# Conditioned transformer block: forget-gate attention, convolution mixer and convolutional gated feed-forward

A Trainium2 kernel in Tile, and a series of changes to it. Each change is traced through the code, then its result is given.

The kernel normalizes and modulates 2048 rows of 1024 features, projects them with high/low split products on TensorE, and leaves attention operands and convolution results in DRAM tiles. Attention walks 8 heads in rounds of `s`, where generators for scores, weights, transposes and values advance together, and `store` writes each head pair's result to `m_at`. `mixed()` multiplies `m_at` and `m_cv` by `w_out` in 64 steps, adds the residual in `kept` and stores the rows to `x1_sc`; `norm2`, `up` and `down` then do the second norm and the gated feed-forward network. ScalarE and VectorE split operands and empty PSUM, and DMAs move the tiles. The framework orders accesses by the program order of readers and writers of each tile, and `K` pins chosen instructions to that order.

## The inputs

The reference program's inputs, by name, type and shape:

~~~text
x: float32 [1, 2048, 1024]
c: float32 [1, 1024]
w_ada: float32 [1, 1024, 6144]
b_ada: float32 [1, 6144]
norm1_g: float32 [1, 1024]
w_in: float32 [1, 1024, 3080]
b_forget: float32 [1, 8]
q_norm_g: float32 [1, 64]
k_norm_g: float32 [1, 64]
conv_mix_w: float32 [1, 3, 512]
w_out: float32 [1, 1024, 1024]
norm2_g: float32 [1, 1024]
w_up: float32 [1, 1024, 5632]
ffn_conv_w: float32 [1, 3, 5632]
w_down: float32 [1, 2816, 1024]
~~~

## The kernel

This version passes the check below. Parts that the changes do not touch are left out, as marked.

~~~python
from contextlib import ExitStack
from itertools import chain
import concourse.bass as bass
import concourse.tile as tile
from concourse import mybir
from concourse.masks import make_identity
from concourse._compat import with_exitstack
F32 = mybir.dt.float32
F32R = mybir.dt.float32r
F16 = mybir.dt.float16
BF16 = mybir.dt.bfloat16
I32 = mybir.dt.int32
AF = mybir.ActivationFunctionType
ALU = mybir.AluOpType
AX = mybir.AxisListType
PSUM = bass.MemoryType.PSUM
DRAM = bass.MemoryType.DRAM
P = 128
S = 2048
D = 1024
H = 8
DH = 64
AW = 512
CD = 512
DFF = 2816
NT = S // P
KD = D // P
NPAIR = DFF // P
EPS = 1e-6
NEG = -1.0e38
LN_PS = 9.704060527839234
WU = (NT + 1) * P
WB = 9
LEAD = 1
GROUP = 2
MID = 7
HS = 1.0
LINES = 528
NTEMP = 7
# ... lines 40 to 59 left out
):
    nc = tc.nc
    V, A, G, T = nc.vector, nc.scalar, nc.gpsimd, nc.tensor
# ... lines 63 to 65 left out
    const = ctx.enter_context(tc.tile_pool(name="const", bufs=1))
    edge = ctx.enter_context(tc.tile_pool(name="edge", bufs=1, side="right"))
    edge.tile([P, 120], F32, name="edge")
    dram = ctx.enter_context(tc.tile_pool(name="dram", bufs=1, space=DRAM))
    q_hi = dram.tile([P, 4, S], F16, name="q_hi")
    q_lo = dram.tile([P, 4, S], F16, name="q_lo")
    k_hi = dram.tile([P, 4, S], F16, name="k_hi")
    k_lo = dram.tile([P, 4, S], F16, name="k_lo")
    v_sc = dram.tile([S, AW], F32, name="v_sc")
    v16_sc = dram.tile([4, S, 2, P], F16, name="v16_sc")
    nf_sc = dram.tile([H, S], F32, name="nf_sc")
    m_at = [dram.tile([P, S], F32, name=f"m_at{i}") for i in range(4)]
    m_cv = [dram.tile([P, S], F32, name=f"m_cv{i}") for i in range(4)]
    x1_sc = [dram.tile([P, D], F32, name=f"x1_sc{i}") for i in range(NT)]
    y_sc = [dram.tile([P, S], F32, name=f"y_sc{i}") for i in range(NPAIR)]
    ident = const.tile([P, P], F32, name="ident")
    make_identity(nc, ident)
    ident_b = const.tile([P, P], BF16, name="ident_b")
    V.tensor_copy(ident_b, ident)
    ones = const.tile([P, P], F32, name="ones")
    V.memset(ones, 1.0)
    maskb = const.tile([P, P], BF16, name="maskb")
    V.memset(maskb, 0.0)
    G.affine_select(out=maskb, in_=maskb, pattern=[[-1, P]], compare_op=ALU.is_ge, fill=NEG, base=0, channel_multiplier=1)
    cst = const.tile([P, P], F32, name="cst")
    g2n = const.tile([P, KD], F32, name="g2n")
    fcw = const.tile([P, 132], F32, name="fcw")
    a1 = const.tile([P, KD], F32, name="a1")
    sh1 = const.tile([P, KD], F32, name="sh1")
    a2 = const.tile([P, KD], F32, name="a2")
    sh2 = const.tile([P, KD], F32, name="sh2")
    cact = const.tile([P, KD], F32, name="cact")
    gq = const.tile([P, 2], F32, name="gq")
    qk = cst[:, 96:102]
    rg = cst[:, 104:112]
    gates = const.tile([P, 2 * D], F32, name="gates")
    halo = const.tile([P, 2 * NPAIR, 2], F32, name="halo")
    G.memset(halo, 0.0)
    bf_b = const.tile([P, H], F32, name="bf_b")
    fg = const.tile([P, H, NT], F32, name="fg")
    vmax = const.tile([P, NT], F32, name="vmax")
    vs = const.tile([P, 1], F32, name="vs")
    vi = const.tile([P, 1], F32, name="vi")
    def rsqrt_steps(pool, v, n, tag):
        b = pool.tile([P, 16], I32, tag=tag + "b", name=tag + "b")[:, 0:n]
        y = pool.tile([P, 16], F32, tag=tag + "y", name=tag + "y")[:, 0:n]
        t = pool.tile([P, 16], F32, tag=tag + "t", name=tag + "t")[:, 0:n]
        yield V.tensor_scalar(b, v.bitcast(I32), 1, None, op0=ALU.logical_shift_right)
        yield V.tensor_scalar(y.bitcast(I32), b, -1.0, 1597463007.0, op0=ALU.mult, op1=ALU.add)
        yield V.tensor_scalar(v, v, -0.5, None, op0=ALU.mult)
        for it in range(3):
            yield V.tensor_tensor(t, y, y, op=ALU.mult)
            yield V.tensor_tensor(t, t, v, op=ALU.mult)
            yield V.scalar_tensor_tensor(v if it == 2 else y, t, 1.5, y, op0=ALU.add, op1=ALU.mult)
    def rsqrt(*args):
        for _ in rsqrt_steps(*args):
            pass
    def pool_copy(dst, src):
        G.tensor_scalar(dst, src, 1.0, 0.0, op0=ALU.mult, op1=ALU.add)
    K = tc.keep_in_program_order
    def mm3(acc, ah, al, bh, bl, first, last, pin=True):
        for a, b, st, sp in ((ah, bh, first, False), (ah, bl, False, False), (al, bh, False, last)):
            ins = T.matmul(acc, lhsT=a, rhs=b, start=st, stop=sp)
            if pin:
                K(ins)
    st = ExitStack()
    end = ctx.enter_context(ExitStack())
    with ExitStack() as ph:
        hap = tc.tile_pool(name="ha", bufs=1, side="right")
        ha = hap.__enter__()
        wpool = ph.enter_context(tc.tile_pool(name="wpool", bufs=8))
        ps_t = ph.enter_context(tc.tile_pool(name="ps_t", bufs=2, space=PSUM))
        ps_m = ph.enter_context(tc.tile_pool(name="ps_m", bufs=6, space=PSUM))
        h_hi = [[None] * 4 for _ in range(KD)]
        h_lo = [[None] * 4 for _ in range(KD)]
        def alloc_h(pool, chunks):
            for k in range(KD):
                for i in chunks:
                    h_hi[k][i] = pool.tile([P, 512], F32R, name=f"hh{k}_{i}")
                    h_lo[k][i] = pool.tile([P, 512], F32R, name=f"hl{k}_{i}")
        alloc_h(ha, (0, 1))
        def w_slice(src, shape):
            raw = wpool.tile(shape, F32, tag="wr", name="wr", bufs=4)
            nc.sync.dma_start(raw, src)
            return w_split(raw, shape)
        def w_split(raw, shape, eng=V):
            hi, lo = [
                wpool.tile([P, LINES], F32R, tag=t, name=t)[:, 0 : AW + H] if shape[1] == AW + H else wpool.tile(shape, F32R, tag=t, name=t)
                for t in ("wh", "wl")
            ]
            A.activation(hi, raw, AF.Copy)
            eng.tensor_tensor(lo, raw, hi.bitcast(F32), op=ALU.subtract)
            return hi, lo
        with ExitStack() as pa:
            ap = pa.enter_context(tc.tile_pool(name="ap", bufs=1, side="right"))
            wap = tc.tile_pool(name="wap", bufs=4)
            wap_pool = wap.__enter__()
            sm = ap.tile([P, P], F32, name="sm")
            sm2 = ap.tile([P, P], F32, name="sm2")
            sm3 = ap.tile([P, P], F32, name="sm3")
# ... lines 166 to 172 left out
            def load_x(ch):
                for i in range(4 * ch, 4 * ch + 4):
                    x_t.append((wap_pool if ch == 1 else ap).tile([P, D], F32, tag="x", name="x_t", bufs=4))
                    nc.sync.dma_start(x_t[i], x[i * P : (i + 1) * P, :])
            load_x(0)
            pt = ps_t.tile([P, 512], F32, tag="tr", name="pt")
# ... lines 179 to 181 left out
            ce = ap.tile([P, KD], F32, name="ce")
# ... lines 183 to 186 left out
            bg = ap.tile([P, KD], F32, name="bg")
            V.scalar_tensor_tensor(bg, cst[:, KD : 2 * KD], 1.0, cst[:, 48:56], op0=ALU.add, op1=ALU.mult)
            wv = []
            def modulation(j, other=()):
                other = iter(other)
                pmod = ps_t.tile([P, 512], F32, tag="tr", name="pmod")
                wa = wap_pool.tile([P, KD, 2 * P], F32, tag="wa", name="wa")
# ... lines 194 to 198 left out
                raw = wap_pool.tile([P, LINES], F32, tag="wvr", name="wvr", bufs=4)[:, 0 : AW + H]
                nc.sync.dma_start(raw, w_in[j * P : (j + 1) * P, 2 * AW : 3 * AW + H])
                acc = [wap_pool.tile([P, 2 * P], F32, tag=f"mo{e}", name="acc", bufs=2) for e in range(2)]
# ... lines 202 to 224 left out
            def normalize(ch):
                ss = ap.tile([P, 16], F32, tag="ss", name="ss", bufs=2)[:, 0:4]
                for t in range(4):
                    i = ch * 4 + t
                    junk = ap.tile([P, D], BF16, tag="junk", name="junk")
# ... lines 230 to 238 left out
            def transpose_in(ch, k):
                pt = ps_t.tile([P, 512], F32, tag="tr", name="pt")
                for t in range(4):
                    K(T.transpose(pt[:, t * P : (t + 1) * P], x_t[ch * 4 + t][:, k * P : (k + 1) * P], ident))
                hf32 = ap.tile([P, 512], F32, tag="hf", name="hf32", bufs=2)
# ... lines 244 to 249 left out
            def value_products(pv, ch, t, k):
                ah, al = h_hi[k][ch][:, t * P : (t + 1) * P], h_lo[k][ch][:, t * P : (t + 1) * P]
                for n in range(2):
                    bh, bl = wv[k][0][:, n * 260 : (n + 1) * 260], wv[k][1][:, n * 260 : (n + 1) * 260]
                    mm3(pv[n][:, 0:260], ah, al, bh, bl, k == 0, k == KD - 1)
            def pin(norms):
                for ins in norms:
                    K(ins)
            early = [[ps_m.tile([P, 512], F32, tag="mm", name="pv") for _ in range(2)] for _ in range(3)]
# ... lines 259 to 283 left out
            for ch in range(4):
                if ch == 1:
                    wap.__exit__(None, None, None)
                    alloc_h(ph.enter_context(tc.tile_pool(name="hb", bufs=1)), (2, 3))
# ... lines 288 to 291 left out
                for t in range(4):
# ... lines 293 to 297 left out
                    else:
                        pv = [ps_m.tile([P, 512], F32, tag="mm", name="pv") for _ in range(2)]
# ... lines 300 to 308 left out
                    if ch:
                        vt = ap.tile([P, AW], F32, tag="vt", name="vt", bufs=1)
                    else:
                        vt = wap_pool.tile([P, AW], F32, tag="wvr", name="vt", bufs=4)
# ... lines 313 to 317 left out
            pt = ps_t.tile([P, 512], F32, tag="tr", name="pt")
# ... lines 319 to 326 left out
        bp = ph.enter_context(tc.tile_pool(name="bp", bufs=2))
        n = [P, P]
        f2 = fg.rearrange("p h t -> p (h t)")
        e_ = bp.tile(n, F32, tag="e_", name="e_", bufs=1)
        s_ = bp.tile(n, F32, tag="s_", name="s_", bufs=1)
        p_ = bp.tile(n, F32, tag="p_", name="p_", bufs=1)
# ... lines 333 to 345 left out
        tri = bp.tile(n, F32, tag="p_", name="tri", bufs=1)
        G.affine_select(out=tri, in_=ones, pattern=[[1, P]], compare_op=ALU.is_ge, fill=0.0, base=0, channel_multiplier=-1)
        blk = bp.tile([P, H, NT], F32, tag="s_", name="blk", bufs=1)
# ... lines 349 to 359 left out
        cum = bp.tile(n, F32, tag="e_", name="cum", bufs=1)
        def running_sum():
            pc = ps_t.tile([P, 512], F32, tag="tr", name="pc")
            K(T.matmul(pc[:, 0:P], lhsT=f2, rhs=tri, start=True, stop=True))
            V.tensor_copy(cum, pc[:, 0:P])
        def running_offset():
            po = ps_t.tile([P, 512], F32, tag="tr", name="po")
            K(T.matmul(po[:, 0:1], lhsT=blk.rearrange("p h t -> p (h t)"), rhs=cum[:, P - 1 : P], start=True, stop=True))
            off = bp.tile([P, 1], F32, name="off", bufs=1)
            V.tensor_copy(off, po[:, 0:1])
            V.tensor_scalar(cum, cum, off, -1.0, op0=ALU.add, op1=ALU.mult)
            V.tensor_scalar(cum, cum, qk[:, 3:4], None, op0=ALU.mult)
            nc.scalar.dma_start(nf_sc.rearrange("h (t k) -> (h t) k", k=P), cum)
        gm = bp.tile([2, 2], F32, name="gm", bufs=1)
        def largest_gains():
            pt = ps_t.tile([P, 512], F32, tag="tr", name="pt")
            K(T.transpose(pt[0:2, 0:P], gq, ident))
            V.tensor_reduce(gm[:, 0:1], pt[0:2, 0:P], axis=AX.X, op=ALU.max, apply_absolute_value=True)
            V.tensor_scalar(gm, ident[0:2, 0:2], gm[:, 0:1], 8.0, op0=ALU.mult, op1=ALU.mult)
        def gain_scales():
            pt = ps_t.tile([P, 512], F32, tag="tr", name="pt")
# ... lines 381 to 391 left out
        vr = bp.tile([1, 1], F32, name="vr", bufs=1)
        def largest_value():
            vm = bp.tile([P, 1], F32, name="vm", bufs=1)
            V.tensor_reduce(vm, vmax, axis=AX.X, op=ALU.max)
            pt = ps_t.tile([P, 512], F32, tag="tr", name="pt")
            K(T.transpose(pt[0:1, 0:P], vm, ident))
            V.tensor_reduce(vr, pt[0:1, 0:P], axis=AX.X, op=ALU.max)
        def value_scale():
            pt = ps_t.tile([P, 512], F32, tag="tr", name="pt")
            K(T.matmul(pt[:, 0:1], lhsT=ones[0:1, :], rhs=vr, start=True, stop=True))
            V.tensor_scalar(vs, pt[:, 0:1], 1.0e-30, None, op0=ALU.max)
            V.tensor_scalar(vs.bitcast(I32), vs.bitcast(I32), 0x7F800000, None, op0=ALU.bitwise_and)
            V.reciprocal(vs, vs)
            V.tensor_scalar(vs.bitcast(I32), vs.bitcast(I32), 0x7F800000, None, op0=ALU.bitwise_and)
            V.tensor_scalar(vs, vs, 16384.0, None, op0=ALU.mult)
            V.reciprocal(vi, vs)
        def value_tile(i):
            vt = bp.tile([P, AW], F32, tag="tf", name="vt")
            nc.sync.dma_start(vt, v_sc[i * P : (i + 1) * P, :])
            def split():
                vo = bp.tile([P, H, P], F16, tag="th", name="vo")
                v3 = vt.rearrange("p (h d) -> p h d", d=DH)
                A.activation(vo[:, :, 0:DH], v3, AF.Copy, scale=vs)
                V.scalar_tensor_tensor(vo[:, :, DH:P], v3, vs, vo[:, :, 0:DH], op0=ALU.mult, op1=ALU.subtract)
                nc.sync.dma_start(
                    v16_sc[:, i * P : (i + 1) * P, :, :].rearrange("r p a d -> p r a d"),
                    vo.rearrange("p (r a) d -> p r a d", a=2),
                )
            return split
        splits = []
        def value_tiles(i):
            if splits:
                splits.pop()()
            if i < NT:
                splits.append(value_tile(i))
        def project(col, gain, dst_hi, dst_lo, hooks, lull):
            w = [w_slice(w_in[k * P : (k + 1) * P, col : col + AW], [P, AW]) for k in range(KD)]
            def finish(i, qn):
                pt = ps_t.tile([P, 512], F32, tag="tr", name="pt")
# ... lines 431 to 434 left out
                tf = bp.tile([P, 512], F32, tag="tf", name="tf")
                th = bp.tile([P, 512], F16, tag="th", name="th")
                tl = bp.tile([P, 512], F16, tag="tl", name="tl")
# ... lines 438 to 443 left out
            for i in range(NT):
                ch, t = divmod(i, 4)
                acc = ps_m.tile([P, 512], F32, tag="mm", name="acc")
# ... lines 447 to 454 left out
                sq = bp.tile([P, 512], F32, tag="z", name="sq")
                A.activation(sq, acc, AF.Square)
                r = bp.tile([P, 16], F32, tag="r", name="r")[:, 0:H]
# ... lines 458 to 460 left out
                qn = bp.tile([P, H, DH], F32, tag="qn", name="qn")
# ... lines 462 to 469 left out
            def finish_last():
                finish(*normed.pop(0))
                if col == 0 and not normed:
                    value_tiles(NT)
            return finish_last
        def modulate(m):
            col, q = ((3, 0), (4, 1), (2, 2), (5, 3))[m // 4][0] * D, m % 4
            acc = bp.tile([P, 256], F32, tag="mo", name="mo", bufs=2)
            for k in range(KD):
                wm = bp.tile([P, 256], F32, tag="wm", name="wm")
# ... lines 480 to 484 left out
            def columns():
                pm = ps_t.tile([P, 512], F32, tag="tr", name="pm")
                for u in range(2):
                    K(T.matmul(
                        pm[:, u : u + 1], lhsT=acc[:, u * P : (u + 1) * P], rhs=ones[:, 0:1], start=True, stop=True
                    ))
                j = q * 2
                if col == 3 * D:
                    V.tensor_tensor(sh2[:, j : j + 2], pm[:, 0:2], cst[:, 24 + j : 26 + j], op=ALU.add)
                else:
                    V.scalar_tensor_tensor(
                        a2[:, j : j + 2], pm[:, 0:2], 1.0, cst[:, 32 + j : 34 + j], op0=ALU.add, op1=ALU.add
                    )
                    V.tensor_tensor(a2[:, j : j + 2], a2[:, j : j + 2], g2n[:, j : j + 2], op=ALU.mult)
            def rows():
                o = (0 if col == 2 * D else D) + q * 256
                pm = ps_t.tile([P, 512], F32, tag="tr", name="pm")
                K(T.matmul(pm[:, 0:256], lhsT=ones, rhs=acc, start=True, stop=True))
                V.tensor_tensor(gates[:, o : o + 256], pm[:, 0:256], gates[:, o : o + 256], op=ALU.add)
            return columns if col in (3 * D, 4 * D) else rows
        pieces = []
        def piece():
            if pieces:
                pieces.pop(0)()
            if taken[1] < 16:
                pieces.append(modulate(taken[1]))
                taken[1] += 1
        taken = [0, 0]
        l1 = bp.tile([P, 88], F32, name="l1", bufs=1)
        up_tiles, seen = [], [0]
        def magnitudes():
            while up_tiles:
                n, t = up_tiles.pop(0)
                K(A.activation(t, t, AF.Abs, accum_out=l1[:, n : n + 1]))
                seen[0] = n + 1
            for n in range(seen[0], min(seen[0] + 1, 88)):
                t = bp.tile([P, 512], F32, tag="wx", name="wx", bufs=1)
                k, i = divmod(n, 11)
                K(nc.sync.dma_start(t, w_up[k * P : (k + 1) * P, i * 512 : (i + 1) * 512]))
                up_tiles.append((n, t))
        def up_scales():
            m = bp.tile([P, 2], F32, name="m", bufs=1)
            t, u = [bp.tile([P, KD], F32, tag=n, name="abs", bufs=1) for n in ("p_", "s_")]
# ... lines 528 to 534 left out
            pt = ps_t.tile([P, 512], F32, tag="tr", name="pt")
# ... lines 536 to 539 left out
            pt = ps_t.tile([P, 512], F32, tag="tr", name="pt")
# ... lines 541 to 555 left out
        def load_head(h):
# ... lines 557 to 560 left out
            for tag, srcs in (("kh", (k_hi,)), ("qs", (q_hi, q_lo)), ("kl", (k_lo,))):
                t = sp.tile([P, S], F16, tag=tag, name=tag)
                for n, src in enumerate(srcs):
                    load(t[n * DH : (n + 1) * DH, :], src[r0:r1, pr, :])
                tiles.append(t)
            t = sp.tile([P, S], F32, tag="nf", name="nf")
            load(t, nf_sc[h].partition_broadcast(P))
            for k in (tiles[0], tiles[2]):
                steps.append(lambda k=k: K(G.tensor_scalar(k[DH:P, :], k[0:DH, :], 1.0, 0.0, op0=ALU.mult, op1=ALU.add)))
            return (*tiles, t), steps
        for j in range(4):
            w = {}
            for name, col in (("x", 3 * AW + H), ("c", 3 * AW + H + 2 * CD), ("b", 3 * AW + H + CD)):
                w[name] = [
                    w_slice(
                        w_in[hf * 512 : (hf + 1) * 512, col + j * P : col + (j + 1) * P].rearrange("(k p) n -> p k n", p=P),
                        [P, 4, P],
                    )
                    for hf in range(2)
                ]
            zp = None
            for ch in range(4):
                if j == 3 and ch == 2:
                    hap.__exit__(None, None, None)
                    sp = st.enter_context(tc.tile_pool(name="sp", bufs=2, side="right"))
# ... lines 586 to 589 left out
                for name in ("x", "c", "b"):
                    pr[name] = ps_m.tile([P, 512], F32, tag="mm", name="pr")
                    for k in range(KD):
                        wh, wl = w[name][k // 4]
                        mm3(pr[name], wh[:, k % 4, :], wl[:, k % 4, :], h_hi[k][ch], h_lo[k][ch], k == 0, k == KD - 1)
                        if (j, ch, k) == (0, 0, MID) and name in "xc":
                            last_q()
                    if j < 3 or (ch, name) == (0, "x"):
                        magnitudes()
                z = bp.tile([P, LINES], F32, tag="z", name="z")[:, 0:514]
                if ch == 0:
                    G.memset(z[:, 0:2], 0.0)
                else:
                    G.tensor_copy(z[:, 0:2], zp[:, 512:514])
                A.activation(z[:, 2:514], pr["x"], AF.Copy)
                V.tensor_tensor(z[:, 2:514], z[:, 2:514], pr["c"], op=ALU.mult)
                zp = z
                if j or ch:
                    piece()
                if (j, ch) == (3, 0):
                    scales = up_scales()
                elif j == 3:
                    next(scales)
                bt = bp.tile([P, 512], F32, tag="qn", name="bt")
                A.activation(bt, pr["b"], AF.Copy)
                y = bp.tile([P, 512], F32, tag="tf", name="y")
                cw = [cst[:, 72 + 4 * m + j : 73 + 4 * m + j] for m in range(3)]
# ... lines 617 to 622 left out
    fb = end.enter_context(tc.tile_pool(name="fb", bufs=1))
    rim = fb.tile([P, 32], F32, name="rim")
    sums, om, osc, oinv = rim[:, 0:16], rim[:, 16:18], rim[:, 18:20], rim[:, 20:21]
    def raw_tile():
        return fq.tile([P, 1024], F32, tag="raw", name="raw", bufs=4)
    def pair_tiles():
        return (
            fq.tile([P, 1024], F32R, tag="hi", name="hi", bufs=4),
            fq.tile([P, 1024], F32R, tag="lo", name="lo", bufs=4),
        )
    def halves(tiles):
        return [[t[:, n * 512 : (n + 1) * 512] for t in tiles] for n in range(2)]
    order = (4, 5, 6, 7, 0, 1, 2, 3)
    wo, kept, src, wp, mp = {}, {}, {}, {}, {}
    def load_out(n):
        hf, k = n // 8, order[n % 8]
        n0 = hf * 512
        wo[k, hf] = t = fb.tile([P, 512], F32, tag=f"wo{k}{hf}", name="wo")
        K(nc.sync.dma_start(t, w_out[k * P : (k + 1) * P, n0 : n0 + 512]))
        if n == 0:
            wo["junk"] = fb.tile([P, 1024], BF16, tag="src7", name="junk")
# ... lines 644 to 647 left out
    def out_scales(pool):
# ... lines 649 to 653 left out
        pt = pool.tile([P, 512], F32, tag="x", name="pt")
# ... lines 655 to 658 left out
        pt = pool.tile([P, 512], F32, tag="x", name="pt")
        K(T.matmul(pt[:, 0:2], lhsT=ones[0:2, :], rhs=gm, start=True, stop=True))
        bits = osc.bitcast(I32)
        K(V.tensor_scalar(osc, pt[:, 0:2], 2.0**-40, 2.0**60, op0=ALU.max, op1=ALU.min))
        K(V.tensor_scalar(bits, bits, 0x7F800000, None, op0=ALU.bitwise_and))
        K(V.reciprocal(osc, osc))
# ... lines 665 to 669 left out
    def load_mixed(Q, i):
        k, cols = order[i], slice(Q * 512, (Q + 1) * 512)
        src[Q, k] = fb.tile([P, 512], F32, tag=f"src{i}", name="src")
        K(nc.sync.dma_start(src[Q, k], m_at[k][:, cols] if k < 4 else m_cv[k - 4][:, cols]))
    def scaled_pair(tile, raw, scale):
        hi, lo = tile[:, 0:512], tile[:, 512:1024]
        K(A.activation(hi, raw, AF.Copy, scale=scale))
        K(V.scalar_tensor_tensor(lo, raw, scale, hi, op0=ALU.mult, op1=ALU.subtract))
        return hi, lo
    def prepare(Q, hf, i):
        k = order[i]
        if Q == 0:
            if i % 2 == 0:
                wp["two"] = fq.tile([P, 2048], F16, tag=("hi", "lo")[hf], name="wp", bufs=4)
            n0 = i % 2 * 1024
            wp[k, hf] = scaled_pair(wp["two"][:, n0 : n0 + 1024], wo[k, hf], osc[:, 1:2])
        if hf == 0:
            mp[Q, k] = scaled_pair(fb.tile([P, 1024], F16, tag=f"wo{k}{Q % 2}", name="mp"), src[Q, k], osc[:, 0:1])
            if Q < 3:
                load_mixed(Q + 1, i)
    def mixed():
        todo = [(Q, hf, i) for Q in range(4) for hf in range(2) for i in range(8)]
        ready = 0
        for n, (Q, hf, i) in enumerate(todo):
            n0, k = hf * 512, order[i]
            rows = [slice((Q * 4 + t) * P, (Q * 4 + t + 1) * P) for t in range(4)]
            while ready < min(n + 3, 64):
                prepare(*todo[ready])
                ready += 1
            if hf == 0 and i == 2:
                kept[Q] = [wide_temp()[:, 0:D] if Q == 1 else raw_tile() for _ in range(4)]
                for xp, r in zip(kept[Q], rows):
                    K(nc.sync.dma_start(xp, x[r, :]))
            if i == 0:
                acc = [ps_d.tile([P, 512], F32, tag="d", name="acc") for _ in range(4)]
            if i != 6:
                for t in range(4):
                    for e in (i,) if i < 7 else (6, 7):
                        a, b = [m[:, t * P : (t + 1) * P] for m in mp[Q, order[e]]]
                        mm3(acc[t], a, b, *wp[order[e], hf], e == 0, e == 7)
            if i == 7:
                for t in range(4):
                    xp = kept[Q][t][:, n0 : n0 + 512]
                    K(V.scalar_tensor_tensor(xp, acc[t], oinv, xp, op0=ALU.mult, op1=ALU.add))
                    if hf:
                        G.dma_start(x1_sc[Q * 4 + t], kept[Q][t])
            yield
    with ExitStack() as ph:
        cs = ph.enter_context(tc.tile_pool(name="cs", bufs=6))
        cp = ph.enter_context(tc.tile_pool(name="cp", bufs=2))
        ps_s = st.enter_context(tc.tile_pool(name="ps_s", bufs=4, space=PSUM, side="right"))
        ps_x = ph.enter_context(tc.tile_pool(name="ps_x", bufs=3, space=PSUM))
        ps_o = ph.enter_context(tc.tile_pool(name="ps_o", bufs=1, space=PSUM))
        def load_values(pr):
            v16 = cp.tile([P, NT, 2, P], F16, tag="v16", name="v16")
            nc.sync.dma_start(v16, v16_sc[pr].rearrange("(t p) a d -> p t a d", p=P))
            return v16
        v16 = [load_values(0)]
        ring = ps_o.tile([P, 512], F32, name="po").rearrange("p (a b d) -> p a b d", b=2, d=DH)
# ... lines 729 to 731 left out
        for h in range(H):
            for u in range(NT // 2):
                rows = [], []
                for p, i in enumerate((NT - 1 - u, u)):
                    w = (i + 1) * P
                    for c0 in range(0, w, 512):
                        rows[p].append((h, u, p, i, c0, min(w - c0, 512), c0 + 512 >= w))
                for n in range(4):
                    chunks += [r[n] for r in rows if n < len(r)]
        products = []
        def product(g):
            if len(products) > g:
                return
            while len(products) < min(g + GROUP, len(chunks)):
# ... lines 746 to 748 left out
                ps = ps_s.tile([P, 512], F32, tag="s", name="ps")
# ... lines 750 to 755 left out
        def scores(un):
            nf = heads[un["h"]][3]
            un["s"] = s_t = cs.tile([P, WU], F32, tag="s", name="s_t", bufs=3)
            mx = cs.tile([P, 4, 4], F32, tag="mx", name="mx")[:, 0:2, :]
            un["l"] = cs.tile([P, 2], F32, tag="l", name="l", bufs=12)
# ... lines 761 to 779 left out
        def weights(un):
            s_t = un["s"]
            nb = cs.tile([P, 2], F32, tag="nb", name="nb")
            K(A.activation(nb, un["mx"], AF.Copy, scale=qk[:, 5:6], bias=LN_PS))
            for p, (_, n, b0) in enumerate(un["parts"]):
                cols = s_t[:, b0 * P : (b0 + n) * P]
                K(A.activation(cols, cols, AF.Exp, bias=nb[:, p : p + 1], scale=qk[:, 4:5], accum_out=un["l"][:, p : p + 1]))
                yield
            un["wide"] = wide = cp.tile([P, 2, WU - WB * P], F16, tag="wide", name="wide", bufs=2)
        def turn(un):
            s_t = un["s"]
            near = cp.tile([P, 2, WB, P], F16, tag="near", name="near", bufs=3)
            far = cp.tile([P, 2, NT + 1 - WB, P], F16, tag="far", name="far", bufs=3)
# ... lines 793 to 798 left out
            def blocks(b0):
                nb = min(4, WB - b0)
                pt = ps_x.tile([P, 512], F32, tag="x", name="pt")
                for b in range(nb):
                    K(T.transpose(pt[:, b * P : (b + 1) * P], s_t[:, (b0 + b) * P : (b0 + b + 1) * P], ident))
                th, tl = [near[:, a, b0 : b0 + nb, :].rearrange("p b n -> p (b n)") for a in range(2)]
                K(A.activation(th, pt[:, 0 : nb * P], AF.Copy))
                late.append((tl, pt[:, 0 : nb * P], th))
            def rest():
                tl, pt, th = late.pop(0)
                K(V.tensor_tensor(tl, pt, th, op=ALU.subtract))
# ... lines 810 to 843 left out
        def store(at, pr, chs):
            for ch in chs:
                pt = ps_x.tile([P, 512], F32, tag="x", name="pt")
                for t in range(4):
                    K(T.transpose(pt[:, t * P : (t + 1) * P], at[:, ch * 4 + t, :], ident))
                tm = cp.tile([P, 512], F32, tag="tm", name="tm", bufs=2)
                K(A.activation(tm, pt, AF.Copy, scale=vi))
                nc.sync.dma_start(m_at[pr][:, ch * 512 : (ch + 1) * 512], tm)
                yield
        units = []
        slow = []
        gated = []
        nu = NT // 2
        for s in range(H * nu + 8):
            h, u = divmod(s, nu)
            run = []
            if h < H:
                if u == 0:
# ... lines 862 to 864 left out
                    if h % 2 == 0:
                        if h:
                            v16.append(load_values(h // 2))
                        at = cp.tile([P, NT, P], F32, tag="at", name="at")
                elif h + 1 < H:
                    steps[u - 1]()
                units.append({"h": h, "u": u, "at": at})
            for back, stage in ((1, weights), (0, scores), (2, turn), (4, values)):
                if 0 <= s - back < H * nu:
                    run.append(stage(units[s - back]))
            if s >= 16 and s % 16 in (0, 4):
                slow.append(store(units[s - 5]["at"], (s - 16) // 16, (0, 3) if s % 16 == 0 else (1, 2)))
            if s % 2 == 0 and 28 <= s < 60:
                gated.append(load_out((s - 28) // 2))
            if (H - 1) * nu <= s < H * nu - 1:
                load_mixed(0, s - (H - 1) * nu)
            if s == 61:
                slow.append(out_scales(ps_x))
            if s == H * nu:
                st.close()
                fq = end.enter_context(tc.tile_pool(name="fq", bufs=2, side="right"))
                ps_d = end.enter_context(tc.tile_pool(name="ps_d", bufs=4, space=PSUM, side="right"))
            n = 0
            while run or n < 3:
                run = [g for g in run if next(g, 1) is None]
                n += 1
                if n == 3:
                    slow = [g for g in slow if next(g, 1) is None]
            if 28 <= s < 60 and s % 2:
                gated[-1][0]()
            if 30 <= s <= 60 and s % 2 == 0:
                gated[(s - 30) // 2][1]()
            if s == H * nu:
                load_mixed(0, 7)
                mix = mixed()
            if s >= H * nu:
                next(mix)
        for g in slow:
            for _ in g:
                pass
    with ExitStack() as ph:
        fp = ph.enter_context(tc.tile_pool(name="fp", bufs=1))
        ps_u = ph.enter_context(tc.tile_pool(name="ps_u", bufs=3, space=PSUM))
        ps_n = ph.enter_context(tc.tile_pool(name="ps_n", bufs=1, space=PSUM))
        def temp():
            return fp.tile([P, 512], F32, tag="t2", name="t2", bufs=NTEMP)
        def wide_temp():
            return fp.tile([P, 1040], F32, tag="w4", name="w4", bufs=5)[:, 0:1026]
        def add_gated(acc, gate, src, dst):
            g = temp()
            K(V.tensor_tensor(g, acc, gate, op=ALU.mult))
            K(V.tensor_tensor(src, src, g, op=ALU.add))
            nc.sync.dma_start(dst, src)
        bt = {}
        def operand(name, k, raw):
            both = fp.tile([P, 1024], F16, tag=f"{name}{k}", name=name)
            bt[name, k] = hi, lo = both[:, 0:512], both[:, 512:1024]
            K(A.activation(hi, raw, AF.Copy))
            K(V.tensor_tensor(lo, raw, hi, op=ALU.subtract))
        diff = lambda o, a, b: K(V.tensor_tensor(o, a, b, op=ALU.subtract))
        xn = {}
        def columns(Q, k):
            pt = ps_n.tile([P, 512], F32, tag="n", name="pt")
            for t in range(4):
                K(T.transpose(pt[:, t * P : (t + 1) * P], xn[Q][t][:, k * P : (k + 1) * P], ident))
            h = temp()
            K(A.activation(h, pt, AF.Identity, bias=sh2[:, k : k + 1], scale=a2[:, k : k + 1]))
            return h
        def last_operands(Q, k):
            b21, t2 = bt["b21", k], bt["t2", k]
            t4 = temp()
            diff(t4, b21[0], t2[0])
            diff(t4, t4, t2[1])
            K(V.tensor_tensor(t4, t4, b21[1], op=ALU.add))
            operand("t4", k, t4)
        def norm2(Q):
            if Q == 0:
                fp.tile([P, 96], F32, name="rim2")
            ss = fp.tile([P, 16], F32, tag="ss", name="ss", bufs=2)[:, 0:4]
            xn[Q] = kept[Q] if Q < 2 else [wide_temp()[:, 0:D] for _ in range(4)]
            if Q >= 2:
                for t in range(4):
                    K(nc.sync.dma_start(xn[Q][t], x1_sc[Q * 4 + t]))
                yield
            for t in range(4):
                junk = fp.tile([P, D], BF16, tag="t2", name="junk", bufs=NTEMP)
                K(A.activation(junk, xn[Q][t], AF.Square, accum_out=ss[:, t : t + 1]))
                if t % 2:
                    yield
            K(V.tensor_scalar(ss, ss, 1.0 / D, EPS, op0=ALU.mult, op1=ALU.add))
            for ins in rsqrt_steps(fp, ss, 4, "r"):
                K(ins)
            for t in range(4):
                K(V.tensor_scalar(xn[Q][t], xn[Q][t], ss[:, t : t + 1], None, op0=ALU.mult))
                if t % 2:
                    yield
            for k in range(4):
                if Q % 2 == 0:
                    for n, name in enumerate(("b11", "b21")):
                        operand(name, k, columns(Q, 4 * n + k))
                        yield
                    continue
                b1 = columns(Q, k)
                yield
                b2, t3 = columns(Q, 4 + k), temp()
                operand("b22", k, b2)
                diff(t3, b2, b1)
                yield
                for e in bt["b11", k]:
                    diff(b1, b1, e)
                operand("t1", k, b1)
                yield
                diff(b2, b2, b1)
                operand("t2", k, b2)
                operand("t3", k, t3)
                yield
                last_operands(Q, k)
                yield
        add = lambda o, a, b: K(V.tensor_tensor(o, a, b, op=ALU.add))
        sub = lambda o, a, b: K(V.tensor_tensor(o, a, b, op=ALU.subtract))
        def high(raw, hi):
            K(A.activation(hi, raw, AF.Copy))
        def low(raw, hi, lo):
            K(V.tensor_tensor(lo, raw, hi, op=ALU.subtract))
        used = [0]
        def up_pair():
            n, j = divmod(used[0], 4)
            used[0] += 1
            return [fb.tile([P, 1024], F16, tag=f"wo{order[2 * j + e]}{n % 2}", name="pair") for e in range(2)]
        def up_weights(i):
            raws = [raw_tile() if i else fp.tile([P, 1024], F32, tag="first", name="raw", bufs=2) for _ in range(2)]
            for raw, ct in zip(raws, (i, NPAIR + i)):
                nc.sync.dma_start(
                    raw.rearrange("p (k n) -> p k n", n=P), w_up[:, ct * P : (ct + 1) * P].rearrange("(k p) n -> p k n", p=P)
# ... lines 999 to 1026 left out
        def first_weights():
            wts = up_weights(0)
            ready["ops"] = next(wts)
            ready["wts"] = wts
            for _ in range(5):
                next(wts)
                yield
        def load_pair(n, i):
            Q, hf = divmod(n, 2)
            raw = raw_tile()
            K(nc.sync.dma_start(raw[:, 0:512], y_sc[i][:, Q * 512 : (Q + 1) * 512]))
            K(nc.sync.dma_start(raw[:, 512:1024], w_down[i * P : (i + 1) * P, hf * 512 : (hf + 1) * 512]))
            return raw
        def split_pair(raw):
            hi, lo = pair_tiles()
            K(A.activation(hi, raw, AF.Copy))
            K(V.tensor_tensor(lo, raw, hi.bitcast(F32), op=ALU.subtract))
            y, wd = halves((hi, lo))
            return (*y, *wd)
        raws, pairs = {}, {}
        def first_pairs(hv):
            for i in range(3):
                raws[4 * hv, i] = load_pair(4 * hv, i)
            yield
            for i in range(3):
                pairs[4 * hv, i] = split_pair(raws.pop((4 * hv, i)))
                yield
            while True:
                yield
        def up(hv):
            def product(acc, pair, name, first):
                ah, al = pair
                for k in range(4):
                    c = slice(k * P, (k + 1) * P)
                    bh, bl = bt[name, k]
                    for a, b, st, sp in (
                        (ah[:, c], bh, first and k == 0, False), (ah[:, c], bl, False, False), (al[:, c], bh, False, k == 3)
                    ):
                        K(T.matmul(acc, lhsT=a, rhs=b, start=st, stop=sp, skip_group_check=True))
            def keep_halo(u, ct):
                if hv == 0:
                    K(A.activation(halo[:, ct, :], u[:, 1024:1026], AF.Copy))
            def tap(u, ct):
                y = wide_temp()[:, 0:1024]
                K(A.activation(y, u[:, 0:1024], AF.Copy, scale=fcw[:, ct : ct + 1]))
                return y
            def taps(y, u, ct):
                for m in (1, 2):
                    K(V.scalar_tensor_tensor(y, u[:, m : m + 1024], fcw[:, m * 44 + ct : m * 44 + ct + 1], y, op0=ALU.mult, op1=ALU.add))
# ... lines 1076 to 1089 left out
            for i in range(NPAIR):
                o11, o12, os2, os4, os3, o22, os1 = ops
                X, Y, Z = [
                    (ps_u.tile([P, 512], F32, tag="u", name="acc") if i % 2 else ps_d.tile([P, 512], F32, tag="d", name="acc"))
# ... lines 1094 to 1117 left out
                next(wts)
                next(wts)
                product(Z, os1, "t1", True)
                p5 = temp()
                K(A.activation(p5, Z, AF.Copy))
                product(Y, os3, "t3", False)
                u3 = temp()
                add(u3, p1, Y)
                add(val[:, 514:1026], u3, p5)
                product(Z, os4, "b22", False)
                next(wts)
                add(gate[:, 514:1026], u2, Z)
                yg = tap(gate, i)
                keep_halo(gate, i)
                next(wts)
                product(Y, o22, "t4", False)
                last = finish(i, p1, Y, gate, val, yg)
            return last
        def down(hv, side):
            todo = [(n, i) for n in range(4 * hv, 4 * hv + 4) for i in range(NPAIR)]
            loaded = split = 3
            for e, (n, i) in enumerate(todo):
                Q, n0 = n // 2, n % 2 * 512
                rows = [slice((Q * 4 + t) * P, (Q * 4 + t + 1) * P) for t in range(4)]
                while split < min(e + 3, len(todo)):
                    if loaded == split:
                        raws[todo[loaded]] = load_pair(*todo[loaded])
                        loaded += 1
                    pairs[todo[split]] = split_pair(raws.pop(todo[split]))
                    split += 1
                while loaded < min(e + 6, len(todo)):
                    raws[todo[loaded]] = load_pair(*todo[loaded])
                    loaded += 1
                if i == 0:
                    acc = [ps_d.tile([P, 512], F32, tag="d", name="acc") for _ in range(4)]
                if i == NPAIR - 3:
                    xs = [fb.tile([P, 512], F32, tag=f"src{n % 2 * 4 + t}", name="xs") for t in range(4)]
                    for xp, r in zip(xs, rows):
                        K(nc.sync.dma_start(xp, x1_sc[r.start // P][:, n0 : n0 + 512]))
                if i != NPAIR - 2:
                    for t in range(4):
                        c = slice(t * P, (t + 1) * P)
                        for j in (i,) if i < NPAIR - 1 else (i - 1, i):
                            yh, yl, wh, wl = pairs[n, j]
                            mm3(acc[t], yh[:, c], yl[:, c], wh, wl, j == 0, j == NPAIR - 1)
                if e < 3 or e % 2 == 0:
                    next(side, None)
                if i == NPAIR - 1:
                    for t in range(4):
                        add_gated(acc[t], gates[:, D + n0 : D + n0 + 512], xs[t], out[rows[t], n0 : n0 + 512])
            for _ in side:
                pass
        steps = {Q: norm2(Q) for Q in range(4)}
        weights = first_weights()
        early = chain(steps[0], (None for _ in range(4)), steps[1], weights)
        for n, _ in enumerate(mix, 8):
            if n >= 17:
                next(early, None)
        for _ in early:
            pass
        for hv in range(2):
            last = up(hv)
            down(hv, last if hv else chain(last, steps[2], steps[3], first_weights()))
_INS = ["x", "c", "w_ada", "b_ada", "norm1_g", "w_in", "b_forget", "q_norm_g", "k_norm_g", "conv_mix_w", "w_out",
        "norm2_g", "w_up", "ffn_conv_w", "w_down"]
_OUTS = [((1, 2048, 1024), "float32")]
def kernel(**inputs):
# ... lines 1185 to 1191 left out
    for name in _INS:
        a = _np.ascontiguousarray(inputs[name])
        arrays[f"in_{name}_dram"] = a
        args.append(nc.dram_tensor(f"in_{name}_dram", a.shape, _mybir.dt.from_np(a.dtype), kind="ExternalInput").ap())
    for i, (shape, dtype) in enumerate(_OUTS):
        dt = _mybir.dt.from_np(_np.dtype(dtype))
        args.append(nc.dram_tensor(f"out_{i}_dram", shape, dt, kind="ExternalOutput").ap())
# ... lines 1199 to 1203 left out
~~~

## The check

Each version is built for the chip and then run in the instruction-level simulator with its race detector on. The run must end, and the outputs must be finite and agree with the reference within bounds. A version can fail by a data race (a PSUM bank conflict among them), a semaphore race, a deadlock, NaN or inf, wrong values, a read of memory that it has not written, or a refusal by the build. The simulator fills memory that was never written with NaN and refuses most reads of bytes that still belong to an earlier tile. Tile gives a tile its slot at its first write; tiles of one tag take their slots in the order in which the code first writes them, while other ready work may be reordered; a deadlock over slots is found when the kernel is built.

## Change 1, to the kernel above

~~~diff
--- before.py
+++ after.py
@@ -884,6 +884,10 @@
                 st.close()
                 fq = end.enter_context(tc.tile_pool(name="fq", bufs=2, side="right"))
                 ps_d = end.enter_context(tc.tile_pool(name="ps_d", bufs=4, space=PSUM, side="right"))
+            if s == H * nu:
+                load_mixed(0, 7)
+                mix = mixed()
+                next(mix)
             n = 0
             while run or n < 3:
                 run = [g for g in run if next(g, 1) is None]
@@ -894,9 +898,6 @@
                 gated[-1][0]()
             if 30 <= s <= 60 and s % 2 == 0:
                 gated[(s - 30) // 2][1]()
-            if s == H * nu:
-                load_mixed(0, 7)
-                mix = mixed()
             if s >= H * nu:
                 next(mix)
         for g in slow:
~~~

The change creates `mixed()` and issues `load_mixed(0, 7)` before the stage loop at `s == H * nu`, and advances `mix` one extra time there. Two things are to be checked: whether the part of `m_at[3]` that `load_mixed(0, 7)` reads is written by `store` earlier in program order, and whether `out_scales` has written `osc` before the first `prepare` reads it.

`load_mixed(0, 7)` takes `k = order[7]`, which is 3, so it reads `m_at[3][:, 0:512]`. The writer of that block is `store` with `pr` 3 and `ch` 0. `(s - 16) // 16` is 3 for `s` 64 and 68, and `s == 64` receives `(0, 3)`. The generator is appended to `slow` in that round, but its body first runs inside the stage loop at `n == 3`, where `nc.sync.dma_start(m_at[pr][:, ch * 512 : (ch + 1) * 512], tm)` is issued.

The load now stands before that loop. The framework makes a read wait for writers that come earlier in program order, and this one has none. The whole 128 by 512 block is loaded unwritten, which the simulator fills with NaN; on a chip the load would fetch whatever DRAM held.

`out_scales` is queued at `s == 61` and advances once per round, so three advances precede the new `next(mix)`. The `prepare` that reads `osc` follows the load in the code, and the load reads the unwritten `m_at[3]` whatever `osc` holds.

Verdict: it produces NaN or inf.

Result: the version produced NaN or inf.

~~~text
NonfiniteError: m_at3_74 has 65536 nan elements, 100%
~~~

## Change 2, to the kernel above

~~~diff
--- before.py
+++ after.py
@@ -697,9 +697,14 @@
                 prepare(*todo[ready])
                 ready += 1
             if hf == 0 and i == 2:
-                kept[Q] = [wide_temp()[:, 0:D] if Q == 1 else raw_tile() for _ in range(4)]
-                for xp, r in zip(kept[Q], rows):
-                    K(nc.sync.dma_start(xp, x[r, :]))
+                if Q < 3:
+                    kept[Q] = [wide_temp()[:, 0:D] if Q == 1 else raw_tile() for _ in range(4)]
+                    for xp, r in zip(kept[Q], rows):
+                        K(nc.sync.dma_start(xp, x[r, :]))
+            if Q == 3 and i == 2:
+                kept[3] = [fb.tile([P, 512], F32, tag=f"src{4 * hf + t}", name="x_q") for t in range(4)]
+                for xp, r in zip(kept[3], rows):
+                    K(nc.sync.dma_start(xp, x[r, n0 : n0 + 512]))
             if i == 0:
                 acc = [ps_d.tile([P, 512], F32, tag="d", name="acc") for _ in range(4)]
             if i != 6:
@@ -709,9 +714,11 @@
                         mm3(acc[t], a, b, *wp[order[e], hf], e == 0, e == 7)
             if i == 7:
                 for t in range(4):
-                    xp = kept[Q][t][:, n0 : n0 + 512]
+                    xp = kept[Q][t][:, n0 : n0 + 512] if Q < 3 else kept[Q][t]
                     K(V.scalar_tensor_tensor(xp, acc[t], oinv, xp, op0=ALU.mult, op1=ALU.add))
-                    if hf:
+                    if Q == 3:
+                        G.dma_start(x1_sc[Q * 4 + t][:, n0 : n0 + 512], xp)
+                    elif hf:
                         G.dma_start(x1_sc[Q * 4 + t], kept[Q][t])
             yield
     with ExitStack() as ph:
~~~

The change keeps the residual rows of `Q == 3` in half-width `fb` tiles under the `src` tags, loading `x` and storing `x1_sc` one column half at a time. Two things are to be checked: whether `prepare` has read each `src[3, k]` before `kept[3]` takes its slot, and whether every later read of those rows comes from `x1_sc` after the half-stores it covers.

`src[3, k]` with `k = order[i]` sits under tag `src{i}` and is read by `prepare(3, 0, i)`, in the two instructions of `scaled_pair`. For `hf == 0`, `kept[3]` takes `src0` to `src3` at step 50. `while ready < min(n + 3, 64)` has by then prepared entries through 52, which is `(3, 0, 4)`. For `hf == 1`, step 58 takes `src4` to `src7`, and all of entries 48 to 55 are prepared. `load_mixed(Q + 1, i)` runs only for `Q < 3`, so no further source claims these slots. Each pinned load of `x` waits for accesses that all stand earlier in the code.

The half-updates and half-stores come at steps 55 and 63, each before its tiles are replaced or dropped. `norm2` uses `kept[Q]` only for `Q < 2`; `norm2(3)` and the `xs` loads of `down` read `x1_sc`. Both are reached only from `down`, after `mix` is exhausted. The Trainium skill's page "DMA: Bandwidth & Descriptors" lets only a completion semaphore order such a read after a write; the framework supplies that wait for both halves.

Verdict: it passes the check.

Result: the version passed the check.

## Change 3, to the kernel above

~~~diff
--- before.py
+++ after.py
@@ -919,45 +919,42 @@
         def operand(name, k, raw):
             both = fp.tile([P, 1024], F16, tag=f"{name}{k}", name=name)
             bt[name, k] = hi, lo = both[:, 0:512], both[:, 512:1024]
-            K(A.activation(hi, raw, AF.Copy))
-            K(V.tensor_tensor(lo, raw, hi, op=ALU.subtract))
-        diff = lambda o, a, b: K(V.tensor_tensor(o, a, b, op=ALU.subtract))
+            A.activation(hi, raw, AF.Copy)
+            V.tensor_tensor(lo, raw, hi, op=ALU.subtract)
+        diff = lambda o, a, b: V.tensor_tensor(o, a, b, op=ALU.subtract)
         xn = {}
         def columns(Q, k):
             pt = ps_n.tile([P, 512], F32, tag="n", name="pt")
             for t in range(4):
                 K(T.transpose(pt[:, t * P : (t + 1) * P], xn[Q][t][:, k * P : (k + 1) * P], ident))
             h = temp()
-            K(A.activation(h, pt, AF.Identity, bias=sh2[:, k : k + 1], scale=a2[:, k : k + 1]))
+            A.activation(h, pt, AF.Identity, bias=sh2[:, k : k + 1], scale=a2[:, k : k + 1])
             return h
         def last_operands(Q, k):
             b21, t2 = bt["b21", k], bt["t2", k]
             t4 = temp()
             diff(t4, b21[0], t2[0])
             diff(t4, t4, t2[1])
-            K(V.tensor_tensor(t4, t4, b21[1], op=ALU.add))
+            V.tensor_tensor(t4, t4, b21[1], op=ALU.add)
             operand("t4", k, t4)
         def norm2(Q):
             if Q == 0:
                 fp.tile([P, 96], F32, name="rim2")
             ss = fp.tile([P, 16], F32, tag="ss", name="ss", bufs=2)[:, 0:4]
             xn[Q] = kept[Q] if Q < 2 else [wide_temp()[:, 0:D] for _ in range(4)]
-            if Q >= 2:
-                for t in range(4):
-                    K(nc.sync.dma_start(xn[Q][t], x1_sc[Q * 4 + t]))
-                yield
             for t in range(4):
+                if Q >= 2:
+                    nc.sync.dma_start(xn[Q][t], x1_sc[Q * 4 + t])
                 junk = fp.tile([P, D], BF16, tag="t2", name="junk", bufs=NTEMP)
-                K(A.activation(junk, xn[Q][t], AF.Square, accum_out=ss[:, t : t + 1]))
-                if t % 2:
-                    yield
-            K(V.tensor_scalar(ss, ss, 1.0 / D, EPS, op0=ALU.mult, op1=ALU.add))
-            for ins in rsqrt_steps(fp, ss, 4, "r"):
-                K(ins)
+                A.activation(junk, xn[Q][t], AF.Square, accum_out=ss[:, t : t + 1])
+            V.tensor_scalar(ss, ss, 1.0 / D, EPS, op0=ALU.mult, op1=ALU.add)
+            rsqrt(fp, ss, 4, "r")
             for t in range(4):
-                K(V.tensor_scalar(xn[Q][t], xn[Q][t], ss[:, t : t + 1], None, op0=ALU.mult))
-                if t % 2:
-                    yield
+                if Q < 2:
+                    G.tensor_scalar(xn[Q][t], xn[Q][t], ss[:, t : t + 1], 0.0, op0=ALU.mult, op1=ALU.add)
+                else:
+                    V.tensor_scalar(xn[Q][t], xn[Q][t], ss[:, t : t + 1], None, op0=ALU.mult)
+            yield
             for k in range(4):
                 if Q % 2 == 0:
                     for n, name in enumerate(("b11", "b21")):
~~~

The change unpins most `norm2` instructions, merges its opening steps into one yield, and moves the row scaling for `Q < 2` to GpSimd. Two things are to be checked: whether tiles sharing tag `t2` always get slots without a circular wait once their users are unpinned, and whether `early` reaches `norm2(1)` only after `mixed` has made its last update of `kept[1]`.

Tag `t2` has `NTEMP = 7` slots, and `mixed` takes none. `norm2` carries at most `b1`, `b2` and `t3` across a yield, and first writes keep the code's order without pins. Beside `mixed`, a new `norm2` tile therefore waits for accesses that all stand earlier in the code, and no circle forms there.

`norm2(0)` now yields once after scaling and eight times in its `k` loop, nine in all. `early` advances from `n >= 17`; nine calls and four `None` make call 14 the opening of `norm2(1)`, at `n` 30. Step 30 is `(1, 1, 6)`. The update of `kept[1][t][:, 512:1024]` belongs to `i == 7`, step 31.

So the squares and the in-place GpSimd scaling see plain `x` in the second half. Step 31 then adds `acc[t]` times `oinv`, unnormalized, to scaled values, and stores those rows to `x1_sc`. `columns(Q, 4 + k)` transposes this half, and `operand("b22", k, b2)` casts it to `F16`. A normalized element is at most 32 in magnitude before `a2` and `sh2`; the unnormalized sum has no such bound, and where it leaves the F16 range `b22` holds nonfinite elements.

Verdict: it produces NaN or inf.

Result: the version produced NaN or inf.

~~~text
NonfiniteError: b22_14195 has 6 nonfinite elements, 0.0091552734375%
~~~
